# A change to a kernel

A Trainium2 kernel in raw Bass for eight cores. Each change is traced through the code before it is run; then its result is given, and at the end why.

## The inputs

From the reference program:

~~~python
D_MODEL = 1024
BATCH = 16
SEQ = 2048
DEPTH = 2
CHUNK = 64
Q_BLOCK = 128
N_MIXERS = 2
N_RET_LAYERS = (DEPTH + 1) // 2
N_MLA_LAYERS = DEPTH // 2
RMS_EPS = 1e-6
ROPE_THETA = 10000.0
RET_HEADS = D_MODEL // 256
RET_QK_DIM = 256
RET_V_DIM = 2 * D_MODEL // RET_HEADS
RET_GAMMA_BASE = -5.0
MLA_HEADS = D_MODEL // 128
MLA_Q_RANK = 384
MLA_KV_RANK = D_MODEL // 4
MLA_NOPE_DIM = 128
MLA_ROPE_DIM = 64
MLA_V_DIM = 128
MLA_QK_DIM = MLA_NOPE_DIM + MLA_ROPE_DIM
MASK_VALUE = -1e30
FFN_DIM = 2816
CONV_WIDTH = 3
kernel_name = "hybrid_retention_mla_convffn_trunk"
def setup_inputs(seed: int = 0) -> dict:
    key = jax.random.key(seed)
    ks = jax.random.split(key, 20)
    def dense(k, lead, fan_in, fan_out):
        return jax.random.normal(k, (lead, fan_in, fan_out), jnp.float32) * (fan_in ** -0.5)
    def gain(k, shape):
        return 1.0 + 0.01 * jax.random.normal(k, shape, jnp.float32)
    R, M, L = N_RET_LAYERS, N_MLA_LAYERS, DEPTH
    ret_in_width = 2 * RET_HEADS * RET_QK_DIM + 2 * RET_HEADS * RET_V_DIM
    mla_in_width = MLA_Q_RANK + MLA_KV_RANK + MLA_ROPE_DIM
    return {
        "x": jax.random.normal(ks[0], (BATCH, SEQ, D_MODEL), jnp.float32),
        "ret_norm": gain(ks[1], (R, D_MODEL)),
        "ret_w_in": dense(ks[2], R, D_MODEL, ret_in_width),
        "ret_gn": gain(ks[3], (R, RET_HEADS, RET_V_DIM)),
        "ret_w_out": dense(ks[4], R, RET_HEADS * RET_V_DIM, D_MODEL),
        "mla_norm": gain(ks[5], (M, D_MODEL)),
        "mla_w_in": dense(ks[6], M, D_MODEL, mla_in_width),
        "mla_q_norm": gain(ks[7], (M, MLA_Q_RANK)),
        "mla_w_qb": dense(ks[8], M, MLA_Q_RANK, MLA_HEADS * MLA_QK_DIM),
        "mla_kv_norm": gain(ks[9], (M, MLA_KV_RANK)),
        "mla_w_kvb": dense(ks[10], M, MLA_KV_RANK, MLA_HEADS * (MLA_NOPE_DIM + MLA_V_DIM)),
        "mla_q_head_norm": gain(ks[11], (M, MLA_QK_DIM)),
        "mla_k_head_norm": gain(ks[12], (M, MLA_QK_DIM)),
        "mla_w_out": dense(ks[13], M, MLA_HEADS * MLA_V_DIM, D_MODEL),
        "ffn_norm": gain(ks[14], (L, D_MODEL)),
        "ffn_w_in": dense(ks[15], L, D_MODEL, 2 * FFN_DIM),
        "ffn_conv_w": jax.random.normal(ks[16], (L, CONV_WIDTH, FFN_DIM), jnp.float32) * (CONV_WIDTH ** -0.5),
        "ffn_conv_b": 0.01 * jax.random.normal(ks[17], (L, FFN_DIM), jnp.float32),
        "ffn_w_out": dense(ks[18], L, FFN_DIM, D_MODEL),
    }
~~~

## The kernel

This version passes the check below. Parts that the changes do not touch are left out, as marked.

~~~python
import numpy as np
from contextlib import ExitStack, contextmanager
import concourse.bass as bass
import concourse.mybir as mybir
from concourse.bass_utils import run_bass_kernel_spmd
F32 = mybir.dt.float32
BF16 = mybir.dt.bfloat16
AF = mybir.ActivationFunctionType
ALU = mybir.AluOpType
D = 1024
S = 2048
NC8 = 8
EPS = 1e-6
THETA = 10000.0
FFN = 2816
NF = FFN // 128
# ... lines 17 to 24 left out
class WPack:
    def __init__(self):
        self.parts = []
        self.index = {}
        self.off = 0
    def add(self, name, arr3):
        a = np.ascontiguousarray(arr3, dtype=np.float32)
        assert a.shape[0] == 128
        n = int(np.prod(a.shape[1:]))
        assert n <= SLOT, (name, a.shape)
        self.index[name] = (self.off, tuple(a.shape[1:]))
        self.parts.append(a.reshape(-1))
        self.off += 128 * n
# ... lines 38 to 40 left out
    def add(name, kc, cols):
        nonlocal off
        idx[name] = (off, (kc, cols))
        off += 128 * kc * cols
# ... lines 45 to 61 left out
def pack_weights(inp):
# ... lines 63 to 73 left out
    for l in range(2):
# ... lines 75 to 78 left out
        for d in range(8):
            wp.add('f%do%d_0' % (l, d), _kt(wo[0:1408, d * 128:(d + 1) * 128]))
            wp.add('f%do%d_1' % (l, d), _kt(wo[1408:2816, d * 128:(d + 1) * 128]))
    mwi = inp['mla_w_in'][0]
    wp.add('mi0', _kt(mwi[:, 0:256])); wp.add('mi1', _kt(mwi[:, 256:512]))
    wp.add('mi2', _kt(np.concatenate([mwi[:, 512:704], np.zeros((1024, 64), np.float32)], axis=1)))
    wqb = inp['mla_w_qb'][0]
    for h in range(8):
        wp.add('mq%d' % h, _kt(np.concatenate([wqb[:, h * 192:(h + 1) * 192], np.zeros((384, 64), np.float32)], axis=1)))
    wkvb = inp['mla_w_kvb'][0].reshape(256, 8, 256)
    wp.add('mkn', _kt(np.ascontiguousarray(wkvb[:, :, 0:128]).reshape(256, 1024)))
    wp.add('mv', _kt(np.ascontiguousarray(wkvb[:, :, 128:256]).reshape(256, 1024)))
    mwo = inp['mla_w_out'][0]
    for h in range(8):
        wp.add('mo%d' % h, _kt(mwo[h * 128:(h + 1) * 128, :]))
    idx, tot = weight_index()
    assert tot == wp.off
    for k in idx:
        assert idx[k] == wp.index[k], k
# ... lines 98 to 104 stand in the diff
    p[:, P_RETGN:P_RETGN + 16] = _col(inp['ret_gn'][0].reshape(-1))
    p[:, P_MLAN:P_MLAN + 8] = _col(inp['mla_norm'][0])
    p[:, P_QN:P_QN + 3] = _col(inp['mla_q_norm'][0])
    p[:, P_KVN:P_KVN + 2] = _col(inp['mla_kv_norm'][0])
    p[:, P_QHN] = inp['mla_q_head_norm'][0][0:128]
    p[0:64, P_QHR] = inp['mla_q_head_norm'][0][128:192]
    p[:, P_KHN] = inp['mla_k_head_norm'][0][0:128]
    p[0:64, P_KHR] = inp['mla_k_head_norm'][0][128:192]
    for l in range(2):
        p[:, P_FFNN + 8 * l:P_FFNN + 8 * l + 8] = _col(inp['ffn_norm'][l])
# ... lines 115 to 141 stand in the diff
        misc[32 + i, 128 + i] = -1.0
# ... lines 143 to 149 stand in the diff
        self.name = name; self.w = None; self.r = {}; self.dsem = None; self.dcnt = 0
class KB:
    def __init__(self, nc, es):
        self.nc = nc; self.es = es
        self.eng = {'pe': nc.tensor, 'act': nc.scalar, 'dve': nc.vector, 'pool': nc.gpsimd, 'sp': nc.sync}
        self.semh = {}
        for e in self.eng:
            self.semh[e] = es.enter_context(nc.semaphore('sem_' + e))
        self.cnt = {e: 0 for e in self.eng}
        self.pend = {e: False for e in self.eng}
# ... lines 160 to 166 stand in the diff
                return
            k, v = tok
            if deps.get(k, 0) < v:
                deps[k] = v
        for b in reads:
            add(b.w)
        for b in writes:
# ... lines 174 to 180 stand in the diff
        for k, v in deps.items():
            if k == e and e == 'pe':
                continue
            if seen.get(k, 0) >= v:
                continue
            if k in self.cnt:
                assert v <= self.cnt[k], ('future dependency', e, k, v, self.cnt[k])
            eng.wait_ge(self.semh[k], v)
            seen[k] = v
    def op(self, e, fn, reads=(), writes=(), signal=True):
        self._waits(e, reads, writes)
        ins = fn(self.eng[e])
        self.nops += 1
        if signal:
            self.cnt[e] += 1
            ins.then_inc(self.semh[e], 1)
            tok = (e, self.cnt[e]); self.pend[e] = False
        else:
            tok = (e, self.cnt[e] + 1); self.pend[e] = True
        for b in reads:
            b.r[e] = tok
        for b in writes:
            b.w = tok; b.r = {}
        return ins
    def dma(self, e, out, in_, reads=(), writes=(), **kw):
        tgt = writes[0]
        if tgt.dsem is None:
# ... lines 208 to 214 stand in the diff
        tok = (tgt.dsem, tgt.dcnt)
        for b in reads:
            b.r[tgt.dsem] = tok
        for b in writes:
# ... lines 219 to 227 stand in the diff
    def __init__(self):
        self.q = []; self.t = 0; self.n = 0
    def add(self, delay, fn, tag=0):
        self.n += 1
        self.q.append((self.t + delay, self.n, tag, fn))
    def tick(self):
        self.t += 1
        due = sorted([x for x in self.q if x[0] <= self.t], key=lambda x: (x[0], x[1]))
        self.q = [x for x in self.q if x[0] > self.t]
        for x in due:
            x[3]()
    def flush(self, maxtag=None):
        while True:
            sel = sorted([x for x in self.q if maxtag is None or x[2] <= maxtag], key=lambda x: (x[0], x[1]))
            if not sel:
                return
            self.q = [x for x in self.q if not (maxtag is None or x[2] <= maxtag)]
            for x in sel:
                x[3]()
class Rot:
    def __init__(self, items):
        self.items = list(items); self.i = 0
    def __call__(self):
        x = self.items[self.i % len(self.items)]; self.i += 1
        return x
def build_program(nseq=2, layers=('ret', 'ffn0', 'mla', 'ffn1')):
    nc = bass.Bass("TRN2", target_bir_lowering=False)
    widx, wtot = weight_index()
# ... lines 256 to 264 stand in the diff
        kb = KB(nc, es)
        uid = [0]
        def sb(name, shape, dt, stack=es):
            uid[0] += 1
            return stack.enter_context(nc.sbuf_tensor("%s_%d" % (name, uid[0]), shape, dt))
        xT = sb("xT", [128, 8, S], F32)
        xb = [Buf('x%d' % i) for i in range(4)]
        ob = [Buf('o%d' % i) for i in range(4)]
        ring = sb("ring", [128, RING, SLOT], BF16)
        ringb = [Buf('ring%d' % i) for i in range(RING)]
        prm = sb("prm_s", [128, NPRM], F32); prmb = Buf('prm')
        identb = sb("identb", [128, 128], BF16)
        negmb = sb("negmb", [128, 128], BF16)
        ones = sb("ones", [128, 128], BF16); constb = Buf('const')
        psum = es.enter_context(nc.psum_tensor("psum", [128, 8, 512], F32))
        pb = [Buf('ps%d' % i) for i in range(8)]
        kb.dma('sp', prm[:], prm_d, writes=[prmb])
        kb.op('dve', lambda e: e.memset(ones[:], 1.0), writes=[constb])
        rotb = sb("rotb", [128, 128], BF16)
        ring_i = [0]
        def wtile(name):
            off, (kc, cols) = widx[name]
            n = kc * cols
            slot = ring_i[0] % RING; ring_i[0] += 1
            src = wts[off:off + 128 * n].rearrange("(p n) -> p n", p=128)
            kb.dma('pool', ring[:, slot, 0:n], src, writes=[ringb[slot]], max_dma_last_dim=8192)
            return ring[:, slot, 0:n].rearrange("p (k c) -> p k c", k=kc), ringb[slot]
        @contextmanager
        def scope():
            with ExitStack() as st:
                yield st
                kb.barrier()
        def MM(out, lhsT, rhs, start, stop, reads, writes, signal=True):
            return kb.op('pe', lambda e: e.matmul(out, lhsT, rhs, start=start, stop=stop), reads, writes, signal)
        def ACT(out, in_, func, reads, writes, **kw):
            return kb.op('act', lambda e: e.activation(out=out, in_=in_, func=func, **kw), reads, writes)
        def TT(out, a, b, op, reads, writes):
            return kb.op('dve', lambda e: e.tensor_tensor(out=out, in0=a, in1=b, op=op), reads, writes)
# ... lines 303 to 320 stand in the diff
            for c in range(8):
                ACT(sqt[:, c % 2, :], xT[:, c, t0:t0 + 512], AF.Square, [xb[tile_i]], [sqtb[c % 2]])
                MM(ps, ones[:], sqt[:, c % 2, :], c == 0, c == 7, [sqtb[c % 2], constb], [psb])
            rms_rstd(ps, psb, D)
            for c in range(8):
                STT(hT[:, c, hcol0:hcol0 + 512], xT[:, c, t0:t0 + 512], prm[:, gain_col + c:gain_col + c + 1],
                    rstd[:], ALU.mult, ALU.mult, [xb[tile_i], prmb, rstdb], [hbuf])
        def ffn_layer(l, after_T0=None):
            with scope() as st:
                hT = sb("f_hT", [128, 8, S], BF16, st); hb = [[Buf('f_h%d_%d' % (i, c)) for c in range(8)] for i in range(4)]
                uT = sb("f_uT", [128, NF, 1024], BF16, st); ub = [Buf('f_u%d' % f) for f in range(NF)]
                halo = sb("f_halo", [128, 2, NF, 2], F32, st); halob = [[Buf('f_halo%d_%d' % (a, f)) for f in range(NF)] for a in range(2)]
                cbuf = sb("f_c", [128, 2, 512], F32, st); cb = [Buf('f_c0'), Buf('f_c1')]
                sbuf = sb("f_s", [128, 2, 512], F32, st); sbb = [Buf('f_s0'), Buf('f_s1')]
                sq8 = sb("f_sq8", [128, 8, 512], BF16, st); sq8b = Buf('f_sq8')
                rota = Rot([0, 1, 2]); rotg = Rot([3, 4, 5]); roty = Rot([6, 7])
                step = 0
                cw = lambda k, f: prm[:, P_CW + (l * 3 + k) * NF + f:P_CW + (l * 3 + k) * NF + f + 1]
                cbias = lambda f: prm[:, P_CB + l * NF + f:P_CB + l * NF + f + 1]
                gcol = P_FFNN + 8 * l
# ... lines 341 to 343 left out
                def norm_b(ti):
                    ps, psb = bank(6 + ti % 2)
# ... lines 346 to 357 left out
                for T in range(2):
                    for f in range(NF):
# ... lines 360 to 371 left out
                        for tt in range(2):
# ... lines 373 to 388 left out
                            if not (T == 0 and tt == 0):
                                STT(cc[:, 0:1], halo[:, 1 - hp, f, 1:2], cw(1, f), cc[:, 0:1], ALU.mult, ALU.add, [halob[1 - hp][f], prmb, cb[k]], [cb[k]])
                                STT(cc[:, 0:2], halo[:, 1 - hp, f, 0:2], cw(0, f), cc[:, 0:2], ALU.mult, ALU.add, [halob[1 - hp][f], prmb, cb[k]], [cb[k]])
                            ACT(sbuf[:, k, :], cc, AF.Silu, [cb[k]], [sbb[k]])
                            TT(uT[:, f, us], sbuf[:, k, :], pa, ALU.mult, [sbb[k], pab], [ub[f]])
                    for d in range(8):
                        wa, wab = wtile('f%do%d_0' % (l, d)); wb_, wbb = wtile('f%do%d_1' % (l, d))
                        for tt in range(2):
                            py, pyb = bank(roty())
                            us = slice(tt * 512, (tt + 1) * 512)
                            ts = slice(T * 1024 + tt * 512, T * 1024 + (tt + 1) * 512)
                            for kk in range(NF):
                                w, wbf = (wa, wab) if kk < 11 else (wb_, wbb)
                                MM(py, w[:, kk % 11, :], uT[:, kk, us], kk == 0, kk == NF - 1, [wbf, ub[kk]], [pyb],
                                   signal=(kk == NF - 1))
                            xi = xb[T * 2 + tt]
                            TT(xT[:, d, ts], xT[:, d, ts], py, ALU.add, [xi, pyb], [xi])
                    if T == 0 and after_T0 is not None:
                        after_T0()
# ... lines 408 to 548 stand in the diff
                ckvn = sb("m_ckvn", [128, 2, S], BF16, so); ckb = [Buf('m_ck%d' % i) for i in range(4)]
                KrT = sb("m_kr", [128, S], BF16, so); krb = [Buf('m_kr%d' % i) for i in range(4)]
                sqkr = sb("m_sqkr", [128, S], BF16, so); sqkrb = [Buf('m_sqkr%d' % i) for i in range(4)]
                mrope = sb("m_rope", [128, 2, S], F32, so); mropeb = Buf('m_rope')
# ... lines 553 to 558 stand in the diff
                    pr, prb = bank(pbank)
                    MM(pr, rotb[:], src_ap, True, True, [constb, src_buf], [prb])
                    return pr, prb
                def rope64_ew(src_ap, src_buf, pr, prb, dst_ap, dst_buf, ts):
                    TT(t12[:, 0, :], src_ap, mrope[:, 0, ts], ALU.mult, [src_buf, mropeb], [tb_[0]])
                    TT(t12[:, 1, :], pr, mrope[:, 1, ts], ALU.mult, [prb, mropeb], [tb_[1]])
                    TT(dst_ap, t12[:, 0, :], t12[:, 1, :], ALU.add, [tb_[0], tb_[1]], [dst_buf])
                with scope() as s1:
                    hT = sb("m_hT", [128, 8, S], BF16, s1); hb = [Buf('m_h%d' % i) for i in range(4)]
                    sq3 = sb("m_sq3", [128, 5, 512], BF16, s1); sq3b = Buf('m_sq3'); sq3c = Buf('m_sq3c')
                    rstd2 = sb("m_rstd2", [128, 512], F32, s1); rstd2b = Buf('m_rstd2')
                    for tt in range(4):
                        rmsnorm_tile(tt * 512, P_MLAN, hT, hb[tt], tt * 512, 6 + tt % 2)
                    wi = [wtile('mi0'), wtile('mi1'), wtile('mi2')]
                    for tt in range(4):
                        ts = slice(tt * 512, (tt + 1) * 512)
                        def proj(fcs):
                            for fc in fcs:
                                w, wbf = wi[fc // 2]; col = (fc % 2) * 128
                                for c in range(8):
                                    MM(psum[:, fc, :], w[:, c, col:col + 128], hT[:, c, ts], c == 0, c == 7, [wbf, hb[tt]], [pb[fc]],
                                       signal=(c == 7))
# ... lines 581 to 584 left out
                        pss, pssb = bank(6)
# ... lines 586 to 593 left out
                        pss, pssb = bank(7)
# ... lines 595 to 602 left out
                for G in range(2):
                    with scope() as s2:
# ... lines 605 to 611 left out
                        P = sb("m_P", [128, 3, 512], BF16, s2); Pb = [Buf('m_P0'), Buf('m_P1'), Buf('m_P2')]
# ... lines 613 to 617 left out
                        dq = Defer()
                        def qchain(h, tt, qp):
                            ts = slice(tt * 512, (tt + 1) * 512)
                            wq, wqb_ = wtile('mq%d' % h); cb0 = 0
# ... lines 622 to 624 left out
                            for c in range(3):
                                MM(pqr, wq[:, c, cb0 + 128:cb0 + 256], cqn[:, c, ts], c == 0, c == 2, [wqb_, cqb[tt]], [pqrb],
                                   signal=(c == 2))
# ... lines 628 to 630 left out
                            def stB():
                                pss, pssb = bank(7)
# ... lines 633 to 703 left out
                        for hl in range(4):
                            h = 4 * G + hl; qp = hl % 2
                            hstep = 0
                            for it in range(4):
                                i0 = it * 512
                                njb = 4 * it + 4
                                def emit_S(jb, i0=i0, it=it):
                                    c0 = max(jb * 128 - i0, 0); N = 512 - c0; ilo = i0 + c0
                                    ps, psb = bank(rots())
                                    MM(ps[:, 0:N], KnT[:, hl, jb * 128:(jb + 1) * 128], QnT[:, qp, ilo:ilo + N], True, False,
                                       [knb[hl][jb // 4], qnb[qp][it]], [psb], signal=False)
                                    diag = jb >= 4 * it
                                    MM(ps[:, 0:N], KrT[:, jb * 128:(jb + 1) * 128], QrT[:, qp, ilo:ilo + N], False, not diag,
                                       [krb[jb // 4], qrb[qp][it]], [psb], signal=not diag)
                                    if diag:
                                        MM(ps[:, 0:128], identb[:], negmb[:], False, True, [constb], [psb])
                                    return ps, psb
                                pend = [emit_S(0), emit_S(1)]
                                for jb in range(njb):
# ... lines 723 to 725 left out
                                    c0 = max(jb * 128 - i0, 0); N = 512 - c0
# ... lines 727 to 742 left out
                            if hl % 2 == 1:
                                wo0 = wtile('mo%d' % (h - 1)); wo1 = wtile('mo%d' % h)
                                for it in range(4):
                                    i0 = it * 512
                                    for d in range(8):
                                        py, pyb = bank(roty())
# ... lines 749 to 759 left out
        kb.barrier()
        tmpst.close()
        def x_load(s, tt):
            ts = slice(tt * 512, (tt + 1) * 512)
            kb.dma('sp', xT[:, :, ts], xin[s][:, :, ts], writes=[xb[tt]])
        def x_store(s, tt):
            ts = slice(tt * 512, (tt + 1) * 512)
# ... lines 767 to 792 left out
        kb.wait_all('sp', ob)
        kb.wait_all('act', ob)
    return nc
_PROG = {}
def _get_prog(nseq, layers):
    key = (nseq, tuple(layers))
    if key not in _PROG:
        _PROG[key] = build_program(nseq, layers)
    return _PROG[key]
def kernel(**inp):
    inp = {k: np.asarray(v) for k, v in inp.items()}
    x = inp['x'].astype(np.float32, copy=False)
    B = x.shape[0]
    nseq = B // NC8
# ... lines 807 to 818 stand in the diff
    return np.ascontiguousarray(o.transpose(0, 3, 2, 1).reshape(B, S, D)).astype(np.float32, copy=False)
~~~

## The check

Each version is built for the chip and then run in the instruction-level simulator with its race detector on. The run must end, and the outputs must be finite and agree with the reference within bounds. A version can fail by a data race, a semaphore race, a deadlock, NaN or inf, wrong values, a read of memory that it has not written, or a refusal by the build. The simulator fills memory that was never written with NaN and refuses most reads of bytes that still belong to an earlier tile. The race detector takes semaphore waits and drains, with what follows from them, as order. Queue order serves between TensorE's matmuls and transposes, except in the row-tile case below; on another engine it does not order a compute instruction's write after an earlier compute instruction's read, whatever the distance. It also counts as data races, when nothing orders them, two engines on one PSUM bank and 32-partition quadrant, reads included; two matmuls from different row tiles of one tiling mode into one bank and quadrant; and two Pool instructions in which different Q7 cores both read or both write the same 16 partitions, the cores being counted from each operand's start partition. A wait on an engine's compute instruction covers its earlier compute instructions. Most reads of SBUF or PSUM bytes last written under another tensor's name are refused, padding included.

## Change 1, to the kernel above

~~~diff
--- before.py
+++ after.py
@@ -98,7 +98,9 @@
     return np.concatenate(wp.parts)
 P_RETN, P_RETGN, P_MLAN, P_QN, P_KVN, P_QHN, P_QHR, P_KHN, P_KHR, P_FFNN, P_CW, P_CB = (
     0, 8, 24, 32, 35, 37, 38, 39, 40, 41, 57, 57 + 132)
-NPRM = 57 + 132 + 44
+P_KDEC = 57 + 132 + 44
+NPRM = P_KDEC + 16
+GAM = [1.0 - 2.0 ** (-5.0 - h) for h in range(4)]
 def pack_params(inp):
     p = np.zeros((128, NPRM), np.float32)
     p[:, P_RETN:P_RETN + 8] = _col(inp['ret_norm'][0])
@@ -115,27 +117,33 @@
         for k in range(3):
             p[:, P_CW + (l * 3 + k) * NF:P_CW + (l * 3 + k + 1) * NF] = _col(inp['ffn_conv_w'][l, k])
         p[:, P_CB + l * NF:P_CB + (l + 1) * NF] = _col(inp['ffn_conv_b'][l])
+    for h in range(4):
+        for b in range(4):
+            p[:, P_KDEC + h * 4 + b] = GAM[h] ** (511.0 - 128 * b - np.arange(128))
     return p
 def const_tables():
     pos = np.arange(S, dtype=np.float64)
     inv = THETA ** (-np.arange(128, dtype=np.float64) / 128.0)
     ang = inv[:, None] * pos[None, :]
-    rrope = np.stack([np.cos(ang), np.sin(ang)], axis=1).astype(np.float32)
+    rtab = np.zeros((4, 4, 128, 4, 512), np.float64)
+    for h in range(4):
+        dec = (256.0 ** -0.5) * GAM[h] ** (1.0 + np.arange(512))
+        for it in range(4):
+            c, s = np.cos(ang[:, it * 512:(it + 1) * 512]), np.sin(ang[:, it * 512:(it + 1) * 512])
+            rtab[h, it] = np.stack([c * dec, s * dec, c, s], axis=1)
+    rtab = rtab.astype(np.float32)
     inv = THETA ** (-np.arange(32, dtype=np.float64) / 32.0)
     ang = np.concatenate([inv, inv])[:, None] * pos[None, :]
     mrope = np.zeros((128, 2, S), np.float32)
     mrope[0:64] = np.stack([np.cos(ang), np.sin(ang)], axis=1).astype(np.float32)
-    dtab = np.zeros((4, 128, S), np.float64)
     p = np.arange(128)[:, None]
-    m = np.arange(S)[None, :]
+    n = np.arange(512)[None, :]
+    ptab = np.zeros((4, 128, 512), np.float64)
     for h in range(4):
-        lg = np.log1p(-2.0 ** (-5.0 - h))
-        t = np.exp(lg * (m - p).astype(np.float64))
-        md = np.arange(128)[None, :]
-        allowed = (p // 64) <= (md // 64)
-        t[:, 0:128] = np.where(allowed, np.exp(lg * np.abs(md - p)), 0.0)
-        dtab[h] = t * (256.0 ** -0.5)
-    dtab = dtab.astype(np.float32)
+        lg = np.log(GAM[h])
+        e = np.where(n < 128, np.abs(p - n) - n - 1.0, -p - 1.0)
+        ptab[h] = np.where((p // 64) <= (n // 64), np.exp(lg * e), 0.0)
+    ptab = ptab.astype(np.float32)
     misc = np.zeros((128, 512), np.float32)
     misc[:, 0:128] = ((p // 64) <= (np.arange(128)[None, :] // 64)).astype(np.float32)
     for i in range(32):
@@ -143,7 +151,7 @@
         misc[i, 128 + 32 + i] = 1.0
     misc[:, 256:384] = np.eye(128, dtype=np.float32)
     misc[:, 384:512] = np.where(misc[:, 0:128] > 0, 0.0, -30000.0)
-    return rrope, mrope, dtab, misc
+    return rtab, mrope, ptab, misc
 class Buf:
     __slots__ = ('name', 'w', 'r', 'dsem', 'dcnt')
     def __init__(self, name):
@@ -160,7 +168,7 @@
         self.seen = {e: {} for e in self.eng}
         self.bar = {}
         self.nops = 0
-    def _waits(self, e, reads, writes):
+    def _waits(self, e, reads, writes, dma=False):
         deps = {}
         def add(tok):
             if tok is None:
@@ -174,7 +182,7 @@
             add(b.w)
             for t in b.r.values():
                 add(t)
-        if e != 'pool':
+        if e != 'pool' or not dma:
             for k, v in self.bar.items():
                 add((k, v))
         eng = self.eng[e]; seen = self.seen[e]
@@ -208,7 +216,7 @@
             self.nsem = getattr(self, 'nsem', 0) + 1
             tgt.dsem = 'd%d_%s' % (self.nsem, tgt.name)
             self.semh[tgt.dsem] = self.es.enter_context(self.nc.semaphore(tgt.dsem))
-        self._waits(e, reads, writes)
+        self._waits(e, reads, writes, True)
         ins = self.eng[e].dma_start(out=out, in_=in_, **kw)
         tgt.dcnt += 16
         ins.then_inc(self.semh[tgt.dsem], 16)
@@ -219,9 +227,19 @@
             b.w = tok; b.r = {}
         return ins
     def barrier(self):
-        for e in ('pe', 'act', 'dve'):
+        for e in ('pe', 'act', 'dve', 'pool'):
             assert not self.pend[e], e
             self.bar[e] = self.cnt[e]
+    def handoff(self, new, old):
+        toks = {}
+        for b in old:
+            for t in [b.w] + list(b.r.values()):
+                if t is not None and toks.get(t[0], 0) < t[1]:
+                    toks[t[0]] = t[1]
+        for b in new:
+            for k, v in toks.items():
+                if k not in b.r or b.r[k][1] < v:
+                    b.r[k] = (k, v)
     def wait_all(self, e, bufs):
         self._waits(e, bufs, ())
 class Defer:
@@ -256,9 +274,9 @@
     xin = nc.dram_tensor("xin", [nseq, 128, 8, S], F32, kind="ExternalInput").ap()
     wts = nc.dram_tensor("wts", [wtot], F32, kind="ExternalInput").ap()
     prm_d = nc.dram_tensor("prm", [128, NPRM], F32, kind="ExternalInput").ap()
-    rrope_d = nc.dram_tensor("rrope", [128, 2, S], F32, kind="ExternalInput").ap()
+    rtab_d = nc.dram_tensor("rtab", [4, 4, 128, 4, 512], F32, kind="ExternalInput").ap()
     mrope_d = nc.dram_tensor("mrope", [128, 2, S], F32, kind="ExternalInput").ap()
-    dtab_d = nc.dram_tensor("dtab", [4, 128, S], F32, kind="ExternalInput").ap()
+    ptab_d = nc.dram_tensor("ptab", [4, 128, 512], F32, kind="ExternalInput").ap()
     misc_d = nc.dram_tensor("misc", [128, 512], F32, kind="ExternalInput").ap()
     xout = nc.dram_tensor("xout", [nseq, 128, 8, S], F32, kind="ExternalOutput").ap()
     with ExitStack() as es:
@@ -303,18 +321,19 @@
         def STT(out, in0, scalar, in1, op0, op1, reads, writes):
             return kb.op('dve', lambda e: e.scalar_tensor_tensor(out=out, in0=in0, scalar=scalar, in1=in1,
                                                                  op0=op0, op1=op1), reads, writes)
+        def PTT(out, a, b, op, reads, writes):
+            return kb.op('pool', lambda e: e.tensor_tensor(out=out, in0=a, in1=b, op=op), reads, writes)
         def RECIP(out, in_, reads, writes):
             return kb.op('dve', lambda e: e.reciprocal(out=out, in_=in_), reads, writes)
         def bank(i):
             return psum[:, i, :], pb[i]
         sqt = sb("sqt", [128, 2, 512], BF16); sqtb = [Buf('sqt0'), Buf('sqt1')]
         rstd = sb("rstd", [128, 512], F32); rstdb = Buf('rstd')
-        lnb_t = sb("lnb", [128, 512], F32); lnbb = Buf('lnb')
         def rms_rstd(ps_ap, ps_buf, nfeat, npart=128, out=None, outb=None):
             if out is None:
                 out, outb = rstd, rstdb
-            ACT(lnb_t[0:npart, :], ps_ap, AF.Ln, [ps_buf], [lnbb], bias=EPS, scale=1.0 / nfeat)
-            ACT(out[0:npart, :], lnb_t[0:npart, :], AF.Exp, [lnbb], [outb], scale=-0.5)
+            ACT(out[0:npart, :], ps_ap, AF.Ln, [ps_buf], [outb], bias=EPS, scale=1.0 / nfeat)
+            ACT(out[0:npart, :], out[0:npart, :], AF.Exp, [outb], [outb], scale=-0.5)
         def rmsnorm_tile(t0, gain_col, hT, hbuf, hcol0, pbank):
             tile_i = t0 // 512
             ps, psb = bank(pbank)
@@ -408,141 +427,184 @@
         def ret_layer():
             with scope() as st:
                 hT = sb("r_hT", [128, 8, S], BF16, st); hb = [Buf('r_h%d' % i) for i in range(4)]
-                rope = sb("r_rope", [128, 2, S], F32, st); ropeb = Buf('r_rope')
-                dt_ = sb("r_dt", [128, S], F32, st); dtb = Buf('r_dt')
+                rt = sb("r_rt", [128, 2, 4, 512], F32, st); rtb = [Buf('r_rt0'), Buf('r_rt1')]
+                pt = sb("r_pt", [128, 512], F32, st); ptb = Buf('r_pt')
                 qT = sb("r_q", [128, 2, S], BF16, st); qb = [Buf('r_q%d' % i) for i in range(4)]
                 kT = sb("r_k", [128, 2, S], BF16, st); kbf = [Buf('r_k%d' % i) for i in range(4)]
                 vt = sb("r_v", [128, 16, 512], BF16, st); vb = [Buf('r_v%d' % i) for i in range(16)]
-                t12 = sb("r_t", [128, 2, 512], F32, st); tb_ = [Buf('r_t0'), Buf('r_t1')]
-                P = sb("r_P", [128, 2, 512], BF16, st); Pb = [Buf('r_P0'), Buf('r_P1')]
-                sg = sb("r_sg", [128, 2, 4, 512], BF16, st); sgb = [Buf('r_sg0'), Buf('r_sg1')]
-                sqn = sb("r_sqn", [128, 4, 512], BF16, st); sqnv = [Buf('r_sqn%d' % i) for i in range(4)]
-                wv_ = sb("r_w", [128, 512], F32, st); wvb = Buf('r_w')
+                sg = sb("r_sg", [128, 2, 4, 512], BF16, st); sgb = [[Buf('r_sg%d_%d' % (i, c)) for c in range(4)] for i in range(2)]
                 u = sb("r_u", [128, 2, 4, 512], BF16, st); ub = [Buf('r_u0'), Buf('r_u1')]
-                dq = Defer()
+                stb = sb("r_stb", [128, 3, 2, 512], BF16, st); stbb = [Buf('r_stb%d' % i) for i in range(3)]
                 scr = sb("r_scr", [128, 2], F32, st); scrb = Buf('r_scr')
-                kb.dma('sp', rope[:], rrope_d, writes=[ropeb])
+                work = sb("r_work", [128, 2, 4, 512], F32, st)
+                ab = [[Buf('r_ab%d_%d' % (i, j)) for j in range(2)] for i in range(2)]
+                w16 = work[:].bitcast(BF16)
+                ktok = [w16[:, 0, :, 0:256], w16[:, 0, :, 256:512]]; ktokb = [Buf('r_kt0'), Buf('r_kt1')]
+                sst = work[:, 1, 0:2, :]; sstb = Buf('r_sst')
+                sqn = [w16[:, 0, vc, 0:512] for vc in range(4)]; sqnb = [Buf('r_sqn%d' % i) for i in range(4)]
+                P = [w16[:, 0, k, 512:1024] for k in range(4)]; Pb = [Buf('r_P%d' % i) for i in range(4)]
+                tg = work[:, 1]; tgb = [Buf('r_tg%d' % i) for i in range(4)]
+                b_rope = [x for y in ab for x in y]
+                b_state = ktokb + [sstb]
+                b_tile = sqnb + Pb + tgb
                 for tt in range(4):
                     rmsnorm_tile(tt * 512, P_RETN, hT, hb[tt], tt * 512, 6 + tt % 2)
-                rotp = Rot([0, 1, 2, 3, 4, 5])
-                rots = Rot([4, 5]); rotx = Rot([6, 7])
-                pcnt = [0]
-                gw = {}
-                def gproj(h, it, par, groups, banks=None):
-                    evs = []
+                rotq = Rot([0, 2, 4]); rotp = Rot([0, 1, 2, 3, 4, 5]); roty = Rot([6, 7])
+                tiles = [(h, it) for h in range(4) for it in range(4)]
+                todo = []
+                def ypop(n):
+                    for _ in range(min(n, len(todo))):
+                        todo.pop(0)()
+                def project_qk(h):
+                    kb.handoff(b_rope, b_tile)
+                    wq, wqb = wtile('rq%d' % h); wk, wkb = wtile('rk%d' % h)
+                    n = 0
+                    for it in range(4):
+                        ts = slice(it * 512, (it + 1) * 512)
+                        par = it % 2
+                        kb.dma('sp', rt[:, par], rtab_d[h, it], writes=[rtb[par]])
+                        for w, wbf, dst, dstb, t0 in ((wq, wqb, qT, qb, 0), (wk, wkb, kT, kbf, 2)):
+                            b0 = rotq(); pp = psum[:, b0:b0 + 2, :]; ppb = [pb[b0], pb[b0 + 1]]
+                            for half in range(2):
+                                for c in range(8):
+                                    MM(psum[:, b0 + half, :], w[:, c, half * 128:(half + 1) * 128], hT[:, c, ts], c == 0, c == 7,
+                                       [wbf, hb[it]], [pb[b0 + half]], signal=(c == 7))
+                            k = n % 2; n += 1
+                            A = work[:, k, 0:2, :]; B = work[:, k, 2:4, :]
+                            TT(A, pp, rt[:, par, t0:t0 + 1, :].to_broadcast([128, 2, 512]), ALU.mult, ppb + [rtb[par]], [ab[k][0]])
+                            TT(B, pp, rt[:, par, t0 + 1:t0 + 2, :].to_broadcast([128, 2, 512]), ALU.mult, ppb + [rtb[par]], [ab[k][1]])
+                            PTT(dst[:, 0, ts], A[:, 0, :], B[:, 1, :], ALU.subtract, ab[k], [dstb[it]])
+                            PTT(dst[:, 1, ts], A[:, 1, :], B[:, 0, :], ALU.add, ab[k], [dstb[it]])
+                            ypop(1)
+                def project_v(h):
+                    kb.handoff(b_state, b_rope)
+                    wva, wvab = wtile('rv%da' % h); wvb_, wvbb = wtile('rv%db' % h)
+                    def vblocks(it):
+                        for tb in range(it * 4, it * 4 + 4):
+                            bi = rotp(); pv, pvb = bank(bi)
+                            for half, (w, wbf) in enumerate(((wva, wvab), (wvb_, wvbb))):
+                                for c in range(8):
+                                    MM(pv[:, half * 256:(half + 1) * 256], hT[:, c, tb * 128:(tb + 1) * 128], w[:, c, :],
+                                       c == 0, c == 7, [wbf, hb[it]], [pvb], signal=(c == 7))
+                            ACT(vt[:, tb, :], pv, AF.Copy, [pvb], [vb[tb]])
+                    def turn(it):
+                        for pair in range(2):
+                            bi = rotp(); pt_, ptb_ = bank(bi)
+                            for j in range(2):
+                                blk = it * 4 + pair * 2 + j
+                                for c in range(2):
+                                    MM(pt_[:, j * 256 + c * 128:j * 256 + (c + 1) * 128], kT[:, c, blk * 128:(blk + 1) * 128], identb[:],
+                                       True, True, [kbf[it], constb], [ptb_], signal=(j == 1 and c == 1))
+                            for j in range(2):
+                                b = pair * 2 + j
+                                ACT(ktok[it % 2][:, b, :], pt_[:, j * 256:(j + 1) * 256], AF.Identity, [ptb_, prmb], [ktokb[it % 2]],
+                                    scale=prm[:, P_KDEC + h * 4 + b:P_KDEC + h * 4 + b + 1])
+                    def state(it):
+                        g512 = float(GAM[h] ** 512)
+                        for c in range(2):
+                            bi = rotp(); ps, psb = bank(bi)
+                            for b in range(4):
+                                MM(ps, ktok[it % 2][:, b, c * 128:(c + 1) * 128], vt[:, it * 4 + b, :], b == 0, b == 3,
+                                   [ktokb[it % 2], vb[it * 4 + b]], [psb], signal=(b == 3))
+                            if it == 0:
+                                kb.op('dve', lambda e: e.tensor_copy(out=sst[:, c, :], in_=ps), [psb], [sstb])
+                                ACT(stb[:, 0, c, :], ps, AF.Copy, [psb], [stbb[0]])
+                            elif it == 1:
+                                STT(sst[:, c, :], sst[:, c, :], g512, ps, ALU.mult, ALU.add, [sstb, psb], [sstb])
+                                ACT(stb[:, 1, c, :], sst[:, c, :], AF.Copy, [sstb], [stbb[1]])
+                            else:
+                                STT(stb[:, 2, c, :], sst[:, c, :], g512, ps, ALU.mult, ALU.add, [sstb, psb], [stbb[2]])
+                    vblocks(0); turn(0); vblocks(1); state(0); turn(1); vblocks(2); state(1); turn(2); vblocks(3); state(2)
+                def gates(h, it, par, groups, banks):
                     if (h, it) not in gw:
                         gw.clear()
                         gw[(h, it)] = (wtile('rg%da' % h), wtile('rg%db' % h))
-                    (wga, wgab), (wgb_, wgbb) = gw[(h, it)]
-                    i0 = it * 512
                     for gc in groups:
-                        w, wbf = (wga, wgab) if gc < 2 else (wgb_, wgbb)
-                        bi = rotx() if banks is None else banks[gc]
-                        pg, pgb = bank(bi)
+                        w, wbf = gw[(h, it)][gc // 2]
+                        pg, pgb = bank(banks[gc])
                         for c in range(8):
-                            MM(pg, w[:, c, (gc % 2) * 128:(gc % 2 + 1) * 128], hT[:, c, i0:i0 + 512], c == 0, c == 7,
+                            MM(pg, w[:, c, (gc % 2) * 128:(gc % 2 + 1) * 128], hT[:, c, it * 512:(it + 1) * 512], c == 0, c == 7,
                                [wbf, hb[it]], [pgb], signal=(c == 7))
-                        evs.append(lambda pg=pg, pgb=pgb, gc=gc: ACT(sg[:, par, gc, :], pg, AF.Silu, [pgb], [sgb[par]]))
-                    return evs
-                tiles = [(h, it) for h in range(4) for it in range(4)]
+                        evs.append(lambda pg=pg, pgb=pgb, gc=gc: ACT(sg[:, par, gc, :], pg, AF.Silu, [pgb], [sgb[par][gc]]))
+                gw = {}
+                evs = []
+                def flush_gates():
+                    for ev in evs:
+                        ev()
+                    evs.clear()
                 for h in range(4):
-                    kb.dma('sp', dt_[:], dtab_d[h], writes=[dtb])
-                    for nm, dst, dstb in (('rq%d' % h, qT, qb), ('rk%d' % h, kT, kbf)):
-                        w, wbf = wtile(nm)
-                        for tt in range(4):
-                            ts = slice(tt * 512, (tt + 1) * 512)
-                            p1, p1b = bank(rotp()); p2, p2b = bank(rotp())
-                            for c in range(8):
-                                MM(p1, w[:, c, 0:128], hT[:, c, ts], c == 0, c == 7, [wbf, hb[tt]], [p1b], signal=(c == 7))
-                            for c in range(8):
-                                MM(p2, w[:, c, 128:256], hT[:, c, ts], c == 0, c == 7, [wbf, hb[tt]], [p2b], signal=(c == 7))
-                            cs = rope[:, 0, ts]; sn = rope[:, 1, ts]
-                            TT(t12[:, 0, :], p1, cs, ALU.mult, [p1b, ropeb], [tb_[0]])
-                            TT(t12[:, 1, :], p2, sn, ALU.mult, [p2b, ropeb], [tb_[1]])
-                            TT(dst[:, 0, ts], t12[:, 0, :], t12[:, 1, :], ALU.subtract, [tb_[0], tb_[1]], [dstb[tt]])
-                            TT(t12[:, 0, :], p2, cs, ALU.mult, [p2b, ropeb], [tb_[0]])
-                            TT(t12[:, 1, :], p1, sn, ALU.mult, [p1b, ropeb], [tb_[1]])
-                            TT(dst[:, 1, ts], t12[:, 0, :], t12[:, 1, :], ALU.add, [tb_[0], tb_[1]], [dstb[tt]])
-                            dq.tick()
-                    dq.flush()
-                    wva, wvab = wtile('rv%da' % h); wvb_, wvbb = wtile('rv%db' % h)
-                    for tb in range(16):
-                        pv, pvb = bank(rotp())
-                        for half, (w, wbf) in enumerate(((wva, wvab), (wvb_, wvbb))):
-                            for c in range(8):
-                                MM(pv[:, half * 256:(half + 1) * 256], hT[:, c, tb * 128:(tb + 1) * 128], w[:, c, :],
-                                   c == 0, c == 7, [wbf, hb[tb // 4]], [pvb], signal=(c == 7))
-                        ACT(vt[:, tb, :], pv, AF.Copy, [pvb], [vb[tb]])
+                    kb.dma('sp', pt[:], ptab_d[h], writes=[ptb])
+                    project_qk(h)
+                    project_v(h)
+                    kb.handoff(b_tile, b_state)
                     if h == 0:
-                        for gc in range(4):
-                            for ev in gproj(0, 0, 0, [gc]):
-                                ev()
+                        gates(0, 0, 0, range(4), {0: 4, 1: 5, 2: 6, 3: 7})
+                        flush_gates()
+                        ACT(scr[:, 0:1], ones[:, 0:1], AF.Ln, [constb], [scrb])
                     for it in range(4):
                         g = h * 4 + it; par = g % 2
                         i0 = it * 512
-                        njb = 4 * it + 4
-                        def emit_S(jb):
-                            c0 = max(jb * 128 - i0, 0); N = 512 - c0; ilo = i0 + c0
-                            bi = rots()
-                            ps, psb = bank(bi)
+                        ts = slice(i0, i0 + 512)
+                        def scores(r):
+                            N = 512 - 128 * r; ilo = i0 + 128 * r
+                            ps, psb = bank(4 + r % 2)
                             for c in range(2):
-                                MM(ps[:, 0:N], kT[:, c, jb * 128:(jb + 1) * 128], qT[:, c, ilo:ilo + N], c == 0, c == 1,
-                                   [kbf[jb // 4], qb[it]], [psb], signal=(c == 1))
-                            return ps, psb
-                        nxt = emit_S(0)
-                        for jb in range(njb):
-                            ps, psb = nxt
-                            if jb + 1 < njb:
-                                nxt = emit_S(jb + 1)
-                            c0 = max(jb * 128 - i0, 0); N = 512 - c0; ilo = i0 + c0
-                            k = pcnt[0] % 2; pcnt[0] += 1
-                            doff = ilo - jb * 128
-                            TT(P[:, k, 0:N], ps[:, 0:N], dt_[:, doff:doff + N], ALU.mult, [psb, dtb], [Pb[k]])
-                            if jb == njb - 2:
-                                ACT(scr[:, 0:1], ones[:, 0:1], AF.Ln, [constb], [scrb])
-                            dq.tick()
+                                MM(ps[:, 0:N], kT[:, c, ilo:ilo + 128], qT[:, c, ilo:i0 + 512], c == 0, c == 1,
+                                   [kbf[it], qb[it]], [psb], signal=(c == 1))
+                            STT(P[r][:, 0:N], ps[:, 0:N], float(GAM[h] ** (-128 * r)), pt[:, 0:N], ALU.mult, ALU.mult,
+                                [psb, ptb], [Pb[r]])
+                        def values(r):
+                            c0 = 128 * r
                             for vc in range(4):
-                                MM(psum[:, vc, c0:c0 + N], vt[:, jb, vc * 128:(vc + 1) * 128], P[:, k, 0:N], jb == 0, jb == njb - 1,
-                                   [vb[jb], Pb[k]], [pb[vc]], signal=(vc == 3))
-                        dq.flush(maxtag=g - 2)
+                                MM(psum[:, vc, c0:512], vt[:, it * 4 + r, vc * 128:(vc + 1) * 128], P[r][:, 0:512 - c0],
+                                   it == 0 and r == 0, r == 3, [vb[it * 4 + r], Pb[r]], [pb[vc]], signal=(vc == 3))
+                        scores(0); scores(1)
+                        if it > 0:
+                            for vc in range(4):
+                                for c in range(2):
+                                    MM(psum[:, vc, :], stb[:, it - 1, c, vc * 128:(vc + 1) * 128], qT[:, c, ts], c == 0, False,
+                                       [stbb[it - 1], qb[it]], [pb[vc]], signal=(c == 1))
+                        ypop(2)
+                        values(0); scores(2); values(1); scores(3)
+                        ypop(2)
+                        values(2); values(3)
                         nx = tiles[g + 1] if g + 1 < 16 else None
-                        gb = {0: 6, 1: 4, 2: 5, 3: 6}
-                        evs = gproj(nx[0], nx[1], 1 - par, [0], gb) if nx else []
+                        gb = {0: 4, 1: 5, 2: 6, 3: 4}
+                        for vc in range(4):
+                            ACT(sqn[vc], psum[:, vc, :], AF.Square, [pb[vc]], [sqnb[vc]])
+                            gcol = P_RETGN + h * 4 + vc
+                            STT(tg[:, vc, :], psum[:, vc, :], prm[:, gcol:gcol + 1], sg[:, par, vc, :], ALU.mult, ALU.mult,
+                                [pb[vc], prmb, sgb[par][vc]], [tgb[vc]])
+                        ypop(2)
+                        if nx:
+                            gates(nx[0], nx[1], 1 - par, [0, 1], gb)
                         pss, pssb = bank(7)
                         for vc in range(4):
-                            ACT(sqn[:, vc, :], psum[:, vc, :], AF.Square, [pb[vc]], [sqnv[vc]])
+                            MM(pss, ones[:], sqn[vc], vc == 0, vc == 3, [sqnb[vc], constb], [pssb], signal=(vc == 3))
+                        rms_rstd(pss, pssb, 512)
                         for vc in range(4):
-                            MM(pss, ones[:], sqn[:, vc, :], vc == 0, vc == 3, [sqnv[vc], constb], [pssb], signal=(vc == 3))
-                        rms_rstd(pss, pssb, 512)
+                            PTT(u[:, par, vc, :], tg[:, vc, :], rstd[:], ALU.mult, [tgb[vc], rstdb], [ub[par]])
                         if nx:
-                            evs += gproj(nx[0], nx[1], 1 - par, [1], gb)
-                            evs += gproj(nx[0], nx[1], 1 - par, [2], gb)
-                        for ev in evs:
-                            ev()
-                        for vc in range(4):
-                            TT(wv_[:], sg[:, par, vc, :], rstd[:], ALU.mult, [sgb[par], rstdb], [wvb])
-                            gcol = P_RETGN + h * 4 + vc
-                            STT(u[:, par, vc, :], psum[:, vc, :], prm[:, gcol:gcol + 1], wv_[:], ALU.mult, ALU.mult,
-                                [pb[vc], prmb, wvb], [ub[par]])
-                        if nx:
-                            for ev in gproj(nx[0], nx[1], 1 - par, [3], gb):
-                                ev()
-                        dq.tick()
+                            gates(nx[0], nx[1], 1 - par, [2], gb)
+                            flush_gates()
+                            gates(nx[0], nx[1], 1 - par, [3], gb)
+                            flush_gates()
+                            ACT(scr[:, 0:1], ones[:, 0:1], AF.Ln, [constb], [scrb])
+                        ypop(2)
                         wo = {}
-                        def ychunk(d, h=h, i0=i0, it=it, par=par, wo=wo):
+                        def ychunk(d, h=h, ts=ts, it=it, par=par, wo=wo):
                             key = 'a' if d < 4 else 'b'
                             if key not in wo:
                                 wo[key] = wtile('ro%d%s' % (h, key))
                             w, wbf = wo[key]
-                            py, pyb = bank(rotx())
+                            py, pyb = bank(roty())
                             for vc in range(4):
                                 MM(py, w[:, vc, (d % 4) * 128:(d % 4 + 1) * 128], u[:, par, vc, :], vc == 0, vc == 3,
                                    [wbf, ub[par]], [pyb], signal=(vc == 3))
-                            TT(xT[:, d, i0:i0 + 512], xT[:, d, i0:i0 + 512], py, ALU.add, [xb[it], pyb], [xb[it]])
-                        late = (4 * nx[1] + 4 + 1) if (nx and nx[0] == h) else 4
+                            TT(xT[:, d, ts], xT[:, d, ts], py, ALU.add, [xb[it], pyb], [xb[it]])
                         for d in range(8):
-                            dq.add(1 + d // 2 if d < 6 else late, (lambda d=d, f=ychunk: f(d)), tag=g)
-                dq.flush()
+                            todo.append(lambda d=d, f=ychunk: f(d))
+                ypop(len(todo))
         def mla_layer():
             with scope() as so:
                 cqn = sb("m_cqn", [128, 3, S], BF16, so); cqb = [Buf('m_cq%d' % i) for i in range(4)]
@@ -553,6 +615,7 @@
                 rstdk = sb("m_rstdk", [128, 16, 4], F32, so); rstdkb = Buf('m_rstdk')
                 rtk = sb("m_rtk", [128, 16, 4], F32, so); rtkb = Buf('m_rtk')
                 xg = sb("m_xg", [128, 512], BF16, so); xgb = Buf('m_xg')
+                lnb_t = sb("m_lnb", [128, 512], F32, so); lnbb = Buf('m_lnb')
                 t12 = sb("m_t", [128, 2, 512], F32, so); tb_ = [Buf('m_t0'), Buf('m_t1')]
                 kb.dma('sp', mrope[:], mrope_d, writes=[mropeb])
                 def rope64_mm(src_ap, src_buf, pbank):
@@ -807,12 +870,12 @@
     xl = np.ascontiguousarray(x.reshape(B, S, 8, 128).transpose(0, 3, 2, 1))
     wts = pack_weights(inp)
     prm = pack_params(inp)
-    rrope, mrope, dtab, misc = const_tables()
+    rtab, mrope, ptab, misc = const_tables()
     nc = _get_prog(nseq, ('ret', 'ffn0', 'mla', 'ffn1'))
     in_maps = []
     for c in range(NC8):
-        in_maps.append({"xin": xl[c * nseq:(c + 1) * nseq], "wts": wts, "prm": prm, "rrope": rrope,
-                        "mrope": mrope, "dtab": dtab, "misc": misc})
+        in_maps.append({"xin": xl[c * nseq:(c + 1) * nseq], "wts": wts, "prm": prm, "rtab": rtab,
+                        "mrope": mrope, "ptab": ptab, "misc": misc})
     res = run_bass_kernel_spmd(nc, in_maps, core_ids=list(range(NC8)))
     outs = [np.asarray(r["xout"]) for r in res.results]
     o = np.concatenate(outs, axis=0)
~~~

### Trace

1. Hunks in order.
 - Params and tables: `P_KDEC` adds 16 columns; `rtab` [4,4,128,4,512] and `ptab` [4,128,512] replace `rrope` and `dtab`.
 - `_waits` gains a `dma` flag: Pool compute takes barrier tokens, while Pool DMAs still do not. `barrier` includes pool.
 - `handoff` copies old buffers' tokens into new buffers' `r`.
 - `PTT` issues a Pool tensor_tensor. `lnb` leaves the global area and `rms_rstd` works in place; `lnb_t` reappears in the MLA scope as `m_lnb`.
 - `ret_layer` is rewritten: `work` is shared by three sets of views, there is a recurrent state (`sst`, `stb`), banks 0-3 hold values, 4-5 scores, 6-7 y/gates/sum.
 - Host inputs are renamed.

2. Tables. `P_KDEC = 233`, `NPRM = 249`, and column `233 + 4h + b` ends at 248, so it is in bounds. The q table carries `256**-0.5 * g^(1+n)`. For block r and query column n' = n - 128r, the scores use `g^(-128r) * g^(-p-1)` with q's `g^(1+n'+128r)`, giving `g^(n'-p)`. For n'<128, the exponent `|p-n|-n-1` gives `g^|p-n|`. Both match the removed `dtab`. The state uses key decay `g^(511-128b-p)` and query `g^(1+n)`, whose product for distance one tile is `g^(512+n-m)`: right. For it=2, sst = g^512*S0+S1: right. For it=3, `stb[2]` = g^512*sst + S2: right.

3. Pool operands. `PTT(dst[:, 0, ts], A[:, 0, :], B[:, 1, :], ...)` has all operands in SBUF, starting at partition 0, fp32 in and bf16 out. The Trainium skill's PSUM page bars GpSimd from PSUM only, and `u`, `tg`, `rstd` are SBUF too. `_waits` skips own-engine tokens only for pe, so Pool waits on its own semaphore where a buffer links two instructions. Every core keeps its own 16 partitions.

4. Does `handoff` lose the rope readers of `work[:, 1, 2:4]`, which no state view covers? `tg[2]`, `tg[3]` lie there, and `b_tile` takes tokens of `b_state` only. The first writers of `ktok` (ACT) and `sst` (DVE) waited for the Pool tokens put in by `handoff(b_state, b_rope)`. `tg` is written by DVE after waits on those state tokens, so the Pool reads precede it by transitivity. The reverse, `handoff(b_rope, b_tile)`, carries Pool's reads of `tg` and PE's reads of `P` and `sqn`. Closed.

5. `w16` aliases. `ktok[0]` takes bf16 columns 0:256 of four rows and `ktok[1]` takes 256:512; `sqn` takes 0:512; `P[k]` takes 512:1024. `turn(2)` rewrites `ktok[0]` after `state(0)`, whose PE reads sit in `ktokb[0].r`. All names belong to the one tensor `work`, each written before its read.

6. PSUM accumulation. At it=0, `values(0)` starts on columns 0:512 and r=1..3 accumulate on 128r:512. At it>0 the state matmul with c=0 starts the full bank and later ones accumulate. In `turn`, each 128-column region is a complete single-matmul group, so bit clearing by a neighbour harms nothing. The signal at the last of four also covers the earlier ones, since ACT waits for `cnt+1`.

7. Who reads one bank from two engines? In `state(0)`, h=0:
`kb.op('dve', lambda e: e.tensor_copy(out=sst[:, c, :], in_=ps), [psb], [sstb])`
`ACT(stb[:, 0, c, :], ps, AF.Copy, [psb], [stbb[0]])`
`rotp` starts at 0: vblocks(0) takes banks 0-3, turn(0) takes 4, 5, vblocks(1) takes 0-3, so c=0 uses bank 4 and c=1 bank 5. Both instructions read bank 4 on all four quadrants.

8. Is there a wait between them? `_waits` does `for b in reads: add(b.w)`; only `for b in writes` walks `b.r`. For `psb`, both add the same PE token. DVE's write target `sstb` holds the rope tokens (DVE, Pool). ACT's write target `stbb[0]` is new at h=0, with no `w` and no `r`. Barrier values predate this scope. So ACT never waits for the copy, nor DVE for the ACT read. Both are released by one sem_pe value and may start together.

9. Could an earlier or later link order them? ACT's preceding instructions are the vblocks(1) copies. They waited on PE, not on this DVE copy, which could not have been issued before the state matmul. The next use of bank 4 by PE waits for both readers, but that orders PE only. At it=1, DVE writes `sst` and ACT reads `sst`, so only DVE touches the bank; at it=2 DVE is alone. The it=0 pair stays open for c=0 and c=1 of every head. The Trainium skill on PSUM bank collisions says ScalarE-read with VectorE-read on one bank and quadrant collides.

10. The tile tail repeats the pattern:
`ACT(sqn[vc], psum[:, vc, :], AF.Square, [pb[vc]], [sqnb[vc]])`
`STT(tg[:, vc, :], psum[:, vc, :], ...)`.
At g=0, vc=0, ACT waits for PE; STT waits for PE, `prmb`, the older gate write `sgb[0][0]` and `tgb[0]` tokens. None of those is the Square's token. The removed block had STT read `wvb`, made from `rstd`, which followed all the Squares through the PE sum and `rms_rstd`; that chain left with it. ACT and DVE therefore also meet unordered on banks 0-3.

11. Other places. The two-bank DVE read `psum[:, b0:b0+2, :]` lists both bank buffers. `rt[:, par]` DMAs wait for DVE readers through `rtb[par].r`. In-place `rms_rstd` waits through `outb`, whose Pool readers are recorded by `PTT`. `ychunk` reads `u` with the Pool token in `ub[par]`. Gates on banks 4-6 wait for the STT score readers or the xT adds.

12. Space. The retention scope swaps 36 KiB (16+8+4+2+4+2) for 40 KiB (16+2+6+16), less 2 KiB of global `lnb`: net about 2 KiB. `RING` is in an unprinted line, so no total can be formed.

13. Forecast: the arithmetic and the alias handoffs hold. The unordered ACT and DVE reads of bank 4 in `state(0)` come first and exist on every schedule, with the Square/STT pair behind them. The expected failure is a PSUM bank conflict reported as a data race.

Verdict before the run: it fails with a data race (chance of passing: 5 in 100).

### Result

The version failed with a data race.

~~~text
PsumBankConflict: PSUM bank conflict (core 0): DVE READ(psum) and the earlier Activation READ(psum) both use PSUM bank 4, partitions 0-31, and nothing orders them: the earlier instruction is Activation instruction #53 and engine DVE is only synchronized with Activation instructions through #48.
Prior Instruction I-708 : ACT Activation out=[dt.bfloat16@r_stb_19_set:[[3072, 128], [1, 512]]] in=[dt.float32@psum_set+2048:[[4096, 128], [1, 512]], 0, 1, 0] func=ActivationFunctionType.Copy  update:S[sem_act]++1
Current Instruction I-706 : DVE TensorCopy out=[dt.float32@r_work_21_set+2048:[[4096, 128], [1, 512]]] in=[dt.float32@psum_set+2048:[[4096, 128], [1, 512]]]  update:S[sem_dve]++1
~~~

## Trying a fix

Steps 7 to 9 found this. Activation #53 (I-708) and DVE I-706 both read `psum_set+2048`, bank 4, at c=0; DVE's `r_work` output at 2048 is `sst`. The Activation copy can read `sst` instead. Step 10's second place, Square against STT, needs the STT to wait for `sqnb[vc]`.

~~~diff
--- before.py
+++ after.py
@@ -509,5 +509,5 @@
                             if it == 0:
                                 kb.op('dve', lambda e: e.tensor_copy(out=sst[:, c, :], in_=ps), [psb], [sstb])
-                                ACT(stb[:, 0, c, :], ps, AF.Copy, [psb], [stbb[0]])
+                                ACT(stb[:, 0, c, :], sst[:, c, :], AF.Copy, [sstb], [stbb[0]])
                             elif it == 1:
                                 STT(sst[:, c, :], sst[:, c, :], g512, ps, ALU.mult, ALU.add, [sstb, psb], [sstb])
@@ -575,5 +575,5 @@
                             gcol = P_RETGN + h * 4 + vc
                             STT(tg[:, vc, :], psum[:, vc, :], prm[:, gcol:gcol + 1], sg[:, par, vc, :], ALU.mult, ALU.mult,
-                                [pb[vc], prmb, sgb[par][vc]], [tgb[vc]])
+                                [pb[vc], prmb, sgb[par][vc], sqnb[vc]], [tgb[vc]])
                         ypop(2)
                         if nx:
~~~

The state bank is then read by DVE alone, and `sstb` carries the copy's token to Activation and its read back to the next DVE write. The STT waits for its own bank's Square, already issued, so no cycle arises. The added DVE reader in `sqnb` only lengthens later waits and handoffs. No bytes are added and the values stay fp32 until the same bf16 rounding. The remaining risk is a fault further on that the early stop hid. Chance of passing: 87 in 100.

The patched version passed the check.

The run confirms that no ordering fault is left that the detector sees, and that the values stay within bounds; no chip ran the patched version. The patch cures both pairs with real semaphore waits, but the two hunks were not tested apart. It adds one order that the bank rule does not ask for: `sstb` covers both halves of `sst`, so the DVE copy for c=1 also waits for Activation's read of the c=0 half. A buffer per half would remove that.

## Why change 1 failed

The deciding rule is that two engines may not access one PSUM bank and quadrant with nothing ordering them, reads included. The message and the Trainium skill's PSUM page both state it. `_waits` orders a read only after the last write, so it never supplies this order by itself. Before the change, Square and STT were kept apart by the chain through `rstd` and `wvb`; the state copies did not exist.

A chip would be harmed whenever the two reads overlap: that page measures ScalarE-read with VectorE-read as error 1004, with colliding readers mostly getting wrong data.

The trace in hindsight. The forecast was right in cause, pair and bank. Steps 7 and 8 decided it: the bank rotation to bank 4, and `for b in reads: add(b.w)`.

Two side claims are false. Step 1 lists the gates under banks 6-7, but `gb = {0: 4, 1: 5, 2: 6, 3: 4}` puts three of the four on banks 4 and 5. Step 11 says "Gates on banks 4-6 wait for the STT score readers or the xT adds". Gate 3 reuses bank 4 after gate 0, so it waits for gate 0's Silu on ACT; at g=0, gate 2 on bank 6 likewise waits for an ACT Silu.

Step 10's second pair, Square and STT on banks 0-3, was never reported, because the failing version stopped at the first pair. The patched version orders it through `sqnb[vc]`, so its pass does not show that the pair would have been reported. The pass bears out, for the simulator, the handoffs, tables and space that the trace left to arithmetic or open.

To carry over. When a change lets ScalarE and VectorE both read one PSUM bank and quadrant, or removes the chain that put one read after the other, check whether the dependency tracker orders a read after another engine's read, not only after the write.
